# A change to a kernel

A Trainium2 kernel in raw Bass. Each change is traced through the code before it is run; then its result is given, and at the end why.

## The inputs

From the reference program:

~~~python
D_MODEL = 2048
BATCH = 1
SEQ = 256
DEPTH = 2
N_A = (DEPTH + 1) // 2
N_B = DEPTH - N_A
D_RNN = D_MODEL
LRU_BLOCK = 256
N_BLK = D_RNN // LRU_BLOCK
CONV_W = 4
LRU_C = 8.0
N_HEADS = D_MODEL // 128
NOPE_D = 128
ROPE_D = 64
QK_D = NOPE_D + ROPE_D
V_D = 128
Q_LORA = 512
KV_LORA = 512
ROPE_THETA = 10000.0
Q_BLOCK = 128
D_FF = ((8 * D_MODEL // 3 + 255) // 256) * 256
NORM_EPS = 1e-6
kernel_name = "yoco_rglru_mla_hybrid"
_drawn_inputs = setup_inputs
def setup_inputs(seed: int = 0) -> dict:
    key = jax.random.key(seed)
    ks = jax.random.split(key, 32)
    f32 = jnp.float32
    def w(k, shape, fan_in):
        return jax.random.normal(k, shape, f32) * (fan_in ** -0.5)
    def gain(k, shape):
        return 1.0 + 0.02 * jax.random.normal(k, shape, f32)
    def bias(k, shape):
        return 0.02 * jax.random.normal(k, shape, f32)
    x = jax.random.normal(ks[0], (BATCH, SEQ, D_MODEL), f32)
    offset = jax.random.randint(ks[1], (BATCH, 1), 0, 1024, dtype=jnp.int32)
    positions = offset + jnp.arange(SEQ, dtype=jnp.int32)[None, :]
    u = jax.random.uniform(ks[2], (N_A, D_RNN), f32, minval=0.9, maxval=0.999)
    a0 = u ** (1.0 / LRU_C)
    lru_lambda = jnp.log(a0) - jnp.log1p(-a0)
    return {
        "x": x,
        "positions": positions,
        "norm_mix": gain(ks[3], (DEPTH, D_MODEL)),
        "norm_ffn": gain(ks[4], (DEPTH, D_MODEL)),
        "lru_w_in": w(ks[5], (N_A, D_MODEL, 2 * D_RNN), D_MODEL),
        "lru_b_in": bias(ks[6], (N_A, 2 * D_RNN)),
        "lru_conv_w": w(ks[7], (N_A, CONV_W, D_RNN), CONV_W),
        "lru_conv_b": bias(ks[8], (N_A, D_RNN)),
        "lru_w_gate": w(ks[9], (N_A, N_BLK, LRU_BLOCK, 2 * LRU_BLOCK), LRU_BLOCK),
        "lru_b_gate": bias(ks[10], (N_A, N_BLK, 2 * LRU_BLOCK)),
        "lru_lambda": lru_lambda,
        "lru_w_out": w(ks[11], (N_A, D_RNN, D_MODEL), D_RNN),
        "lru_b_out": bias(ks[12], (N_A, D_MODEL)),
        "kv_norm_in": gain(ks[13], (D_MODEL,)),
        "w_dkv": w(ks[14], (D_MODEL, KV_LORA + ROPE_D), D_MODEL),
        "kv_latent_norm": gain(ks[15], (KV_LORA,)),
        "w_ukv": w(ks[16], (KV_LORA, N_HEADS, NOPE_D + V_D), KV_LORA),
        "k_norm": gain(ks[17], (QK_D,)),
        "w_dq": w(ks[18], (N_B, D_MODEL, Q_LORA), D_MODEL),
        "q_latent_norm": gain(ks[19], (N_B, Q_LORA)),
        "w_uq": w(ks[20], (N_B, Q_LORA, N_HEADS, QK_D), Q_LORA),
        "q_norm": gain(ks[21], (N_B, QK_D)),
        "w_o": w(ks[22], (N_B, N_HEADS * V_D, D_MODEL), N_HEADS * V_D),
        "ffn_w_in": w(ks[23], (DEPTH, D_MODEL, 2 * D_FF), D_MODEL),
        "ffn_w_out": w(ks[24], (DEPTH, D_FF, D_MODEL), D_FF),
    }
def setup_inputs(seed=0):
    import zlib
    import numpy as np
    out = dict(_drawn_inputs(seed))
    spreads = {}
    factors = {'norm_mix': 4.633,
     'norm_ffn': 2.833,
     'lru_b_gate': 8.0,
     'kv_norm_in': 8.0,
     'kv_latent_norm': 8.0,
     'k_norm': 8.0,
     'q_latent_norm': 8.0,
     'q_norm': 8.0,
     'lru_b_out': 2.974}
    for name, (base, spread) in spreads.items():
        noise = np.random.default_rng([zlib.crc32(name.encode()), seed]).standard_normal(out[name].shape)
        drawn = base * np.exp(spread * noise) if base else spread * noise
        out[name] = __import__('jax').numpy.asarray(drawn.astype(out[name].dtype))
    for name, factor in factors.items():
        out[name] = (out[name] * factor).astype(out[name].dtype)
    return out
~~~

## The kernel

This version passes the check below. Parts that the changes do not touch are left out, as marked.

~~~python
from contextlib import ExitStack
import numpy as np
import concourse.bass as bass
from concourse import mybir
F32 = mybir.dt.float32
F32R = mybir.dt.float32r
I32 = mybir.dt.int32
ALU = mybir.AluOpType
ACT = mybir.ActivationFunctionType
AX = mybir.AxisListType
P = 128
SEQ = 256
NT = SEQ // P
D = 2048
KT = D // P
FF = 5632
W = 512
KC = 4
FB = FF // W
# ... lines 20 to 32 left out
C_LOUT = C_GEL + 16
C_UP0 = C_LOUT + 16
# ... lines 35 to 38 left out
C_WO = C_PAIR + 2 * PAIRS
C_UP1 = C_WO + 16
C_DOWN1 = C_UP1 + 8 * FB
CHUNKS = C_DOWN1 + 4 * FB
DOWN_C = (C_LOUT, C_DOWN0, C_WO, C_DOWN1)
DOWN_G = (4, 2 * FB, 4, 2 * FB)
DOWN_G0 = (0, 4, 4 + 2 * FB, 8 + 2 * FB)
HI0 = {"x": 0, "lru": 16, 0: 80, 1: 96, "mix": 112, 2: 128}
LO0 = {"x": 0, 0: 16, 1: 32, "mix": 48, 2: 64}
G_MIX0, G_FFN0, G_KV, G_MIX1, G_FFN1, G_CKV, G_CQ, G_KN, G_QN = 0, 16, 32, 48, 64, 80, 84, 88, 89
ROWS_A = 90
B_IN, CONV_W, CONV_B = 0, 32, 96
# ... lines 51 to 67 stand in the diff
    return 4 * g if g < 2 else 8 + 4 * (g % 2)
TWO_PI = (6.28125, float(np.floor((2 * np.pi - 6.28125) * 2 ** 20) / 2 ** 20))
TWO_PI += (float(2 * np.pi - sum(TWO_PI)),)
PI_DOWN = 3.1415925
def build_program(nc, a, out):
    x, positions = a["x"], a["positions"]
    ctx = ExitStack()
    with ctx:
        def sb(name, shape, dt=F32, stack=ctx):
            return stack.enter_context(nc.sbuf_tensor(name, shape, dt))
        def sem(name):
            return ctx.enter_context(nc.semaphore(name))
        h = sb("h", [P, NT, D])
        act = sb("act", [P, KT, 2, SEQ], F32R)
        act_hi, act_lo = (act[:, :, part, :] for part in range(2))
        with nc.sbuf_tensor("raw", [P, 4, KC, W], F32) as raw_t:
            pass
        raw_lo_t = sb("raw_lo", [P, 4, KC, W], F32R)
        w_hi_t = sb("w_hi", [P, 4, KC, W], F32R)
        with nc.sbuf_tensor("t_raw", [P, LO_TILES, W], F32) as t_raw:
            pass
        w_lo_t = sb("w_lo", [P, LO_TILES, W], F32R)
# ... lines 90 to 97 stand in the diff
        utmp = sb("utmp", [P, 4, 260])
        ident = sb("ident", [P, P])
        mask = sb("mask", [P, 3 * P])
# ... lines 101 to 113 left out
        with nc.sbuf_tensor("feat", [P, 4 * FB, SEQ], F32) as feat:
# ... lines 115 to 133 left out
        with ExitStack() as over:
            sb("feat_0_19", [P, 20, SEQ], F32, over)
            bout = sb("bout", [P, D], F32, over)
            rows = sb("rows", [P, 3, P], F32, over)
            sp = sb("sp", [P, 6, KT], F32, over)
            diag = sb("diag", [P, NT, P], F32, over)
# ... lines 140 to 147 stand in the diff
        cq = flat[:, 5 * SEQ:5 * SEQ + NT * Q_LORA].rearrange("p (t d) -> p t d", t=NT)
        gate_in = [gtmp[:, t, :].rearrange("p (a b) -> p a b", a=2) for t in range(NT)]
        gate_in += [utmp[:, 2 * t:2 * t + 2, 0:SEQ] for t in range(NT)]
# ... lines 151 to 155 left out
        SS_X, SS_D, SS_T, RS = 0, 2, 10, 12
# ... lines 157 to 161 left out
        w0_in = [sem(f"w0_in{kk}") for kk in range(KC - 1)]
# ... lines 163 to 170 left out
        w_hi_done = sem("w_hi_done")
        w_lo_done = sem("w_lo_done")
        chunk_used = sem("chunk_used")
# ... lines 174 to 194 left out
        rstd_done = sem("rstd_done")
        ms_done = sem("ms_done")
# ... lines 197 to 231 left out
        side_copied = sem("side_copied")
# ... lines 233 to 237 left out
        g_sum = sem("g_sum")
        g_sum_hi = sem("g_sum_hi")
# ... lines 240 to 245 stand in the diff
        p1_done = sem("p1_done")
        u_step = sem("u_step")
        u_done = sem("u_done")
        c_gate = sem("c_gate")
# ... lines 250 to 309 left out
        def _(sp_):
# ... lines 311 to 390 left out
        def col(row_tile, c):
            return cols[:, row_tile, c:c + 1]
        def stat(c, n=1):
            return stats[:, c:c + n]
        gain = {"x": G_MIX0, 0: G_FFN0, 1: G_KV, "mix": G_MIX1, 2: G_FFN1}
        def hT_bank(kind, b, q):
            return ps[((4, 5), (6, 7), (0, 2), (1, 3))[b][q // 2] if kind == 1 else 2 * b + q // 2]
        def hT_psum(kind, b, q):
            return hT_bank(kind, b, q)[:, (q % 2) * SEQ:(q % 2 + 1) * SEQ]
# ... lines 400 to 419 left out
        def gate_block_done(eng, n):
            if n % 2:
                eng.wait_ge(chunk_used, C_GATE + n // 2 + 1)
            else:
                eng.wait_ge(gate_half, n // 2 + 1)
        def source_ready(eng, d, g):
            if d == 0:
                eng.wait_ge(y_done, g + 1)
            elif d == 2:
                eng.wait_ge(o_done, 2 * g + 2)
            else:
                eng.wait_ge(gT_act, g % FB + (FB * (d // 2) + 1))
        def chunk_size(n):
            if C_DKV <= n < C_DQ:
                return 2 * DKV
# ... lines 435 to 451 stand in the diff
            banks = banks_of((half + d) % 2 == 1)[0]
            return banks if d % 2 else [banks[n] for n in (0, 2, 1, 3)]
# ... lines 454 to 458 left out
        def _(act):
            A = nc.scalar
            def split(m, s, of_pair=False):
# ... lines 462 to 465 left out
                if not (isinstance(m, int) and m == 0):
                    act.wait_ge(chunk_used, 4 * m + s - 3)
                A.activation(flat_chunk(w_hi, s, size), flat_chunk(raw, s, size), ACT.Copy).then_inc(w_hi_done, 1)
            def act_tiles(kind, b):
                if kind != "x":
                    act.wait_ge(hT_mm, kind * NB + b + 1)
                for q in range(4):
                    k = 4 * b + q
                    if kind == "x":
# ... lines 475 to 484 stand in the diff
                                     ACT.Copy).then_inc(hT_copied, 1)
            def squares(d, b):
# ... lines 487 to 493 left out
            def stationary(d, g, slot):
                source_ready(act, d, g)
                if d in (1, 3):
                    act.wait_ge(chunk_used, DOWN_C[d] + (2 * g - 2 if g >= 4 else 2 * g - 6))
                elif d == 2:
                    act.wait_ge(chunk_used, C_PAIR if g < 2 else DOWN_C[d] - (g == 2))
                else:
                    act.wait_ge(chunk_used, DOWN_C[d] - 3 + g)
                A.activation(act_hi[:, slot:slot + 4, :], feat[:, 4 * (g % FB):4 * (g % FB) + 4, :],
                             ACT.Copy).then_inc(st_hi, 1)
# ... lines 504 to 509 left out
            def split_sums(m, s, q, e, tiles=UP_TILES, g_no=None):
                b21, b12 = tiles[1], tiles[2]
                first = slice(0, b21 + 1, b21)
                act.wait_ge(chunk_used, 4 * m + s - 3)
                if g_no is not None:
                    act.wait_ge(g_sum, g_no + 1)
                    j = g_no % (2 * len(DOWN_SUMS)) % 3
                    A.activation(s_hi[:, j, :, :], s_raw[:, j, :, :], ACT.Copy).then_inc(g_sum_hi, 1)
                act.wait_ge(raw_in[s], 16 * m + 16)
                A.activation(w_hi[s][:, first, :], raw[s][:, first, :], ACT.Copy)
                A.activation(w_hi[s][:, 3, :], raw[s][:, 3, :], ACT.Copy)
                act.wait_ge(t_sum, 3 * q + 1)
                A.activation(sum_hi_tiles(e)[:, 0:2, :], sum_tiles(t_raw, e)[:, 0:2, :], ACT.Copy).then_inc(sum_hi, 1)
                act.wait_ge(t_sum, 3 * q + 2)
                A.activation(w_hi[s][:, b12, :], raw[s][:, b12, :], ACT.Copy).then_inc(sum_hi, 1)
                act.wait_ge(t_sum, 3 * q + 3)
                A.activation(sum_hi_tiles(e)[:, 2, :], sum_tiles(t_raw, e)[:, 2, :], ACT.Copy).then_inc(w_hi_done, 1)
# ... lines 527 to 535 left out
            def two_pass(f):
                d = 2 * f + 1
                c0 = DOWN_C[d]
                def p1_out(n, half):
                    act.wait_ge(chunk_used, c0 + n + 1)
                    act.wait_ge(h_shared, 2 * f + half)
                    A.activation(gtmp[:, 0, :], banks_of(half == 0)[1][0][:, :], ACT.Copy).then_inc(p1_done, 1)
# ... lines 543 to 579 left out
                        squares(d, 1)
                    split((DOWN_C[d] + n + 4) // 4, n % 4)
                into_next(d, DOWN_C[d] + KT)
# ... lines 583 to 598 stand in the diff
                        if u in (3, 4) and isinstance(i, int) and i == FB - 1:
                            stationary(d + 1, u - 3, act_slot(u - 3))
# ... lines 601 to 614 stand in the diff
                    if u == 3:
                        act.wait_ge(side_done, f + 1)
                        A.activation(s_hi, side, ACT.Copy).then_inc(side_hi, 1)
                    if u == 7:
                        act.wait_ge(chunk_used, c0 + 8)
                        act.wait_ge(rstd_done, d + 1)
# ... lines 621 to 632 stand in the diff
                act.wait_ge(w0_in[kk] if kk < KC - 1 else raw_in[0], 16)
                A.activation(w_hi[0][:, kk, :], raw[0][:, kk, :],
                             ACT.Copy).then_inc(w_hi_done if kk == KC - 1 else w0_hi, 1)
            def first_tile(k):
                act.wait_ge(xT_mm, k + 1)
                A.activation(act_hi[:, k, :], xT_psum(0, k), ACT.Copy,
                             scale=col(0, gain["x"] + k)).then_inc(act_hi_done, 1)
            def half_split(s, half):
                act.wait_ge(raw_in[s] if half else half_in[s], 16)
                two = slice(2 * half, 2 * half + 2)
                A.activation(w_hi[s][:, two, :], raw[s][:, two, :],
                             ACT.Copy).then_inc(w_hi_done if half else half_hi, 1)
# ... lines 645 to 660 left out
            def rec_hi_block(n):
# ... lines 662 to 666 left out
                A.activation(rec_split[:, n % 4, 0, :, :], feat[:, 2 * n:2 * n + 2, :], ACT.Copy).then_inc(rec_hi, 1)
            for n in range(C_REC, C_GATE):
                j = n // 4
                if n == 5:
                    act.wait_ge(lam_done, 1)
                    A.activation(sp[:, 1, :], sp[:, 0, :], ACT.Exp, scale=-1.0).then_inc(lam_exp, 1)
# ... lines 673 to 696 left out
            def decay_tiles(k0):
# ... lines 698 to 703 left out
                for k in range(k0, k0 + 4):
                    A.activation(feat[:, 32 + k % 8, :], feat[:, 16 + k, :], ACT.Exp,
                                 scale=decay[:, 0, k:k + 1]).then_inc(a_done, 1)
# ... lines 707 to 710 left out
                for k in range(k0, k0 + 4):
                    A.activation(feat[:, 16 + k, :], feat[:, 16 + k, :], ACT.Tanh,
                                 scale=decay[:, 1, k:k + 1]).then_inc(tanh_done, 1)
# ... lines 714 to 743 left out
            for j in range(8):
# ... lines 745 to 750 left out
                for k in (2 * j, 2 * j + 1):
                    A.activation(act_hi[:, k, :], feat[:, k, :], ACT.Copy,
                                 scale=col(0, G_MIX1 + k)).then_inc(act_hi_done, 1)
                if j == 7:
                    act.wait_ge(rstd_done, 2)
                    act.wait_ge(act_lo_done, LO0["mix"] + 16)
                    for t in range(NT):
                        for hf in range(2):
                            A.activation(ckr[:, t, hf * HALF:(hf + 1) * HALF], ps[4 + 2 * hf + t][:, 0:HALF], ACT.Copy,
                                         scale=stat(RS + 4 + t)).then_inc(ckr_done, 1)
# ... lines 761 to 769 left out
            def latent_hi(i, g0):
                act.wait_ge(cT_mm, i + 1)
                for q in range(LT):
                    A.activation(act_hi[:, 4 * i + q, :], latent_psum(i, q), ACT.Copy,
                                 scale=col(0, g0 + q)).then_inc(c_hi, 1)
# ... lines 775 to 786 left out
            def pair(m, u, live=True, mid=True, old=True, first=False, group=None):
# ... lines 788 to 813 left out
                if mid:
                    act.wait_ge(t_mm, p)
                    A.activation(knT[:, :, :].rearrange("p e s -> p (e s)"), ps[4][:, :], ACT.Copy, scale=col(0, G_KN))
                    A.activation(qnT[:, :, :].rearrange("p e s -> p (e s)"), ps[5][:, :], ACT.Copy,
                                 scale=col(0, G_QN)).then_inc(t_act, 1)
# ... lines 819 to 829 left out
                if old:
                    act.wait_ge(o_mm, p - 1)
                    A.activation(feat[:, bass.ds(2 * p - 4, 2), :], ps[7][:, :].rearrange("p (e s) -> p e s", e=2),
                                 ACT.Copy).then_inc(o_done, 1)
# ... lines 834 to 852 left out
        def _(dve):
            V = nc.vector
            def split(m, s, of_pair=False, to=w_lo):
# ... lines 856 to 858 left out
                dve.wait_ge(w_hi_done, 4 * m + s + 1)
                V.tensor_tensor(flat_chunk(to, s, size), flat_chunk(raw, s, size),
                                flat_chunk(w_hi, s, size).bitcast(F32), ALU.subtract).then_inc(w_lo_done, 1)
            def lo_tile(k, src, g):
                return V.scalar_tensor_tensor(out=act_lo[:, k, :], in0=src, scalar=g,
                                              in1=act_hi[:, k, :].bitcast(F32), op0=ALU.mult, op1=ALU.subtract)
            def act_tiles(kind, b):
                for q in range(4):
                    k = 4 * b + q
                    if kind == "x":
                        dve.wait_ge(act_hi_done, k + 1)
                    elif q % 2 == 0:
# ... lines 871 to 891 stand in the diff
                V.tensor_tensor(t4, b12, b21, ALU.add).then_inc(t_sum, 1)
            def split_sums(m, s, q, e):
                dve.wait_ge(sum_hi, 2 * q + 1)
                V.tensor_tensor(sum_tiles(w_lo_t, e)[:, 0:2, :], sum_tiles(t_raw, e)[:, 0:2, :],
                                sum_hi_tiles(e)[:, 0:2, :].bitcast(F32), ALU.subtract)
                dve.wait_ge(sum_hi, 2 * q + 2)
                dve.wait_ge(t_sum, 3 * q + 3)
                V.tensor_tensor(flat_chunk(raw_lo, s, KC * W), flat_chunk(raw, s, KC * W),
                                flat_chunk(w_hi, s, KC * W).bitcast(F32), ALU.subtract)
                dve.wait_ge(w_hi_done, 4 * m + s + 1)
                V.tensor_tensor(sum_tiles(w_lo_t, e)[:, 2, :], sum_tiles(t_raw, e)[:, 2, :],
                                sum_hi_tiles(e)[:, 2, :].bitcast(F32), ALU.subtract).then_inc(w_lo_done, 1)
            def shared_add(shared, n_p1, n_done):
                n = 2 * n_p1
                dve.wait_ge(p1_done, n_p1 + 1)
                V.tensor_tensor(mix[:, 0, :], gtmp[:, 0, :], shared[2][:, :], ALU.add).then_inc(u_step, 1)
                dve.wait_ge(u_step, n + 1)
                V.tensor_tensor(gtmp[:, 1, :], mix[:, 0, :], shared[3][:, :], ALU.add).then_inc(u_step, 1)
                dve.wait_ge(u_step, n + 2)
                V.tensor_tensor(mix[:, 1, :], gtmp[:, 1, :], shared[1][:, :], ALU.add)
                V.tensor_tensor(mix[:, 0, :], mix[:, 0, :], shared[1][:, :], ALU.add).then_inc(u_done, 1)
                dve.wait_ge(u_done, n_done + 1)
            def down_sums(f, n):
                d, g_no = 2 * f + 1, down_sum_no(n)
                v, o, j = n % PASS_UNITS, 2 * len(DOWN_SUMS) * f + g_no, g_no % 3
                m, s = (DOWN_C[d] + n) // 4, n % 4
                dve.wait_ge(gT_act, FB * f + v // 2 + 1)
                dve.wait_ge(chunk_used, 4 * m + s - 3)
                a11, a21 = feat[:, 2 * v, 0:P], feat[:, 2 * v, P:SEQ]
                a12, a22 = feat[:, 2 * v + 1, 0:P], feat[:, 2 * v + 1, P:SEQ]
                V.tensor_tensor(s_raw[:, j, 0, :], a22, a21, ALU.subtract).then_inc(g_sum_step, 1)
                V.tensor_tensor(s_raw[:, j, 2, :], a11, a21, ALU.subtract)
                dve.wait_ge(g_sum_step, 2 * o + 1)
                V.scalar_tensor_tensor(out=s_raw[:, j, 1, :], in0=s_raw[:, j, 0, :], scalar=-1.0, in1=a11,
                                       op0=ALU.mult, op1=ALU.subtract).then_inc(g_sum_step, 1)
                dve.wait_ge(g_sum_step, 2 * o + 2)
                V.tensor_tensor(s_raw[:, j, 3, :], a12, s_raw[:, j, 1, :], ALU.add).then_inc(g_sum, 1)
                sums(m, s, down_unit_no(f, n), g_no % 2, DOWN_TILES)
# ... lines 930 to 942 left out
            def results_to_h(d, half, units):
                result = pass_banks(d, half)
# ... lines 945 to 983 left out
            def two_pass(f):
# ... lines 985 to 996 left out
                for n in range(DOWN_UNITS - 4):
# ... lines 998 to 1006 left out
                    if n + 4 < DOWN_UNITS and down_sum(n + 4):
                        down_sums(f, n + 4)
# ... lines 1009 to 1012 left out
                    into_next(d, DOWN_C[d] + DOWN_UNITS, PASS_UNITS)
            def up(f, c0, d):
# ... lines 1015 to 1029 stand in the diff
                    dve.wait_ge(chunk_used, 8 * i + (c0 + 8))
                    for t in range(NT):
                        V.tensor_tensor(gtmp[:, t, :], gtmp[:, t, :], result[2 * t][:, :], ALU.add).then_inc(c_gate, 1)
                    for t in range(NT):
                        k = V.tensor_tensor(mix[:, t, :], result[2 * t + 1][:, :], mix[:, t, :], ALU.subtract)
                    k.then_inc(r_done, 1)
                    dve.wait_ge(r_done, i + S_BLOCKS * f)
                    dve.wait_ge(silu_done, i + (FB * f + 1))
# ... lines 1038 to 1066 stand in the diff
                        V.tensor_tensor(side[:, :, 2, :], a11, a21, ALU.subtract).then_inc(u_done, 1)
                        dve.wait_ge(u_side, 2 * f + 1)
                        V.scalar_tensor_tensor(out=side[:, :, 1, :], in0=side[:, :, 0, :], scalar=-1.0, in1=a11,
                                               op0=ALU.mult, op1=ALU.subtract).then_inc(u_side, 1)
                        dve.wait_ge(u_side, 2 * f + 2)
                        V.tensor_tensor(side[:, :, 3, :], a12, side[:, :, 1, :], ALU.add).then_inc(side_done, 1)
                    if u == 4:
# ... lines 1074 to 1093 stand in the diff
                ins.then_inc(prep, 1)
                dve.wait_ge(prep, n_prep[0])
# ... lines 1096 to 1106 left out
            def columns(n, r, c0, c1, bank):
                dve.wait_ge(cols_mm, n)
                V.tensor_copy(cols[:, r, c0:c1], bank[:, c0:c1]).then_inc(cols_done, 1)
            def first_split(kk):
                if kk < KC - 1:
                    dve.wait_ge(w0_hi, kk + 1)
                else:
                    dve.wait_ge(w_hi_done, 1)
                V.tensor_tensor(w_lo[0][:, kk, :], raw[0][:, kk, :], w_hi[0][:, kk, :].bitcast(F32),
                                ALU.subtract).then_inc(w_lo_done if kk == KC - 1 else w0_lo, 1)
            def first_tile(k):
                dve.wait_ge(act_hi_done, k + 1)
                lo_tile(k, xT_psum(0, k), col(0, gain["x"] + k)).then_inc(act_lo_done, 1)
            def half_split(s, half):
                if half:
                    dve.wait_ge(w_hi_done, s + 1)
# ... lines 1123 to 1125 left out
                V.tensor_tensor(w_lo[s][:, two, :], raw[s][:, two, :], w_hi[s][:, two, :].bitcast(F32),
                                ALU.subtract).then_inc(w_lo_done if half else half_lo, 1)
# ... lines 1128 to 1421 left out
        def _(pool):
            G = nc.gpsimd
# ... lines 1424 to 1441 left out
            def rstd(ss, rs, n, width, signal):
                step(G.tensor_scalar(stat(rs, n), stat(ss, n), 1.0 / width, EPS, ALU.mult, ALU.add))
                G.tensor_tensor(stat(rs, n), stat(rs, n), minus_half[:, 0:n], ALU.pow).then_inc(signal, 1)
            pool.wait_ge(w_lo_done, 2)
# ... lines 1446 to 1450 left out
            pool.dma_start(bout[:, :], a["lru_b_out"][0:1, :].broadcast_to([P, D])).then_inc(bout_in, 16)
            pool.wait_ge(bout_in, 16)
            for t in range(NT):
                i = G.tensor_tensor(h[:, t, :], h[:, t, :], bout[:, :], ALU.add)
            i.then_inc(bout_added, 1)
            pool.wait_ge(sin_done, 1)
            for kind in range(2):
                for t in range(NT):
                    for half in range(2):
                        cut = slice(32 * half, 32 * half + 32)
                        other = slice(32 - 32 * half, 64 - 32 * half)
                        G.tensor_tensor(rope_c[:, kind, t, cut], ang[:, 7, t, :], rope_g[:, kind, cut], ALU.mult)
# ... lines 1463 to 1471 stand in the diff
            step(G.memset(qrT[0:ROPE, 1, :], 0.0))
            G.memset(stat(POOL_SLOT), 0.0).then_inc(qz_done, 1)
            pool.wait_ge(c_sq, 1)
            rstd(SS_C, RS_C, 2, KV_LORA, c_rstd)
            for t in range(NT):
                for e in range(2):
                    step(G.tensor_scalar(stat(SS_KR4 + 2 * t + e), stat(SS_KR + t), 1.0, QK * EPS, ALU.mult, ALU.add))
            pool.wait_ge(cq_sq, 2)
            rstd(SS_Q, RS_Q, 2, Q_LORA, c_rstd)
            with pool.Fori(0, PAIRS) as p:
                for n, (ss_ready, ss, more, rs, signal) in enumerate((
                        (k_ss, SS_K, SS_KR4, RS_K, k_rs), (q_ss, SS_QH, QK_EPS4, RS_QH, q_rs))):
                    pool.wait_ge(ss_ready, p + 1)
                    G.tensor_tensor(stat(rs, 4), stat(ss, 4), stat(more, 4), ALU.add).then_inc(pair_step, 1)
                    pool.wait_ge(pair_step, 4 * p + (2 * n + 1))
                    G.tensor_tensor(stat(rs, 4), stat(rs, 4), stat(INV_QK4, 4), ALU.mult).then_inc(pair_step, 1)
                    pool.wait_ge(pair_step, 4 * p + (2 * n + 2))
# ... lines 1489 to 1494 stand in the diff
            def products(outs, k, t_of, s, kk, c0, width, first, last):
                for t in range(NT):
                    hi, lo = (buf[:, k, t * P:(t + 1) * P] for buf in (act_hi, act_lo))
                    passes = ((hi, w_hi), (hi, w_lo), (lo, w_hi))
                    for n, (x_part, w_part) in enumerate(passes):
                        wp = t_of(w_part, s, kk)[:, c0:c0 + width]
                        i = T.matmul(outs[t], x_part, wp, start=first and n == 0, stop=last and n == 2)
                return i
            def chunk_rows(buf, s, kk):
                return buf[s][:, kk, :]
            def chunk(m, s, outs, k0, first, last, width=W, rows_of=chunk_rows, between=None, at=2, low_parts=0):
                pe.wait_ge(w_lo_done, 4 * m + s + 1)
# ... lines 1507 to 1512 left out
                i.then_inc(chunk_used, 1)
# ... lines 1514 to 1521 left out
            def transpose_g(n, banks):
                pe.wait_ge(g_done, n)
                for q in range(4):
                    for t in range(NT):
                        i = T.transpose(banks[q // 2][:, (q % 2) * SEQ + t * P:(q % 2) * SEQ + (t + 1) * P],
                                        gtmp[:, t, q * P:(q + 1) * P], ident[:, :])
                i.then_inc(gT_mm, 1)
# ... lines 1529 to 1534 left out
            def plain_unit(s, k0, result, first, last, ks=(0, 1), tiles=UP_TILES, lo=raw_lo, halves=(0, 1)):
                for kk in ks:
                    for t in range(NT):
                        for half in halves:
                            w = tuple(buf[s][:, tiles[2 * half + kk], :] for buf in (w_hi, lo))
                            i = product(result[2 * t + half], x_tile(k0 + kk, t), w, first and kk == 0,
                                        last and kk == 1)
                return i
# ... lines 1543 to 1551 left out
            def sum_unit(s, e, j, k0, result, shared, first, last, gT_needed, tiles=UP_TILES):
                own = [tuple(buf[s][:, n, :] for buf in (w_hi, raw_lo)) for n in tiles]
                t1, t3, t4 = ((sum_hi_tiles(e)[:, n, :], sum_tiles(w_lo_t, e)[:, n, :]) for n in range(3))
                s1, s2, s3, s4 = ((s_hi[:, j, r, :], s_lo[:, j, r, :]) for r in range(4))
                b11, b21, t2, b22 = own
                product(result[0], x_tile(k0 + 1, 0), b21, False, False)
                product(result[2], x_tile(k0 + 1, 1), t4, False, False)
                product(result[1], s4, b22, False, False)
                product(shared[2], s2, t2, first, last)
                product(shared[3], s3, t3, first, last)
                if first:
                    pe.wait_ge(gT_act, gT_needed)
# ... lines 1564 to 1583 stand in the diff
                        e.then_inc(chunk_used, 1)
                for u in range(8):
                    pe.wait_ge(act_lo_done, LO0[d] + max(8, 2 * u + 2))
                    pe.wait_ge(w_lo_done, c0 + u + 1)
# ... lines 1588 to 1596 stand in the diff
                for n in units:
                    if half == 0:
                        pe.wait_ge(w_lo_done, DOWN_C[d] + n + 1)
                    i = plain_unit(n, tile_of(d, 0, n), pass_banks(d, 0), n == 0, False, tiles=DOWN_TILES, lo=w_lo, halves=(half,))
                    if half:
                        i.then_inc(chunk_used, 1)
            def projection_unit(d, n, between=None):
                half, v = divmod(n, KT // 2)
                s, k0, result = n % 4, tile_of(d, half, v), pass_banks(d, half)
# ... lines 1606 to 1612 left out
                pe.wait_ge(w_lo_done, DOWN_C[d] + n + 1)
# ... lines 1614 to 1624 left out
                i.then_inc(chunk_used, 1)
# ... lines 1626 to 1628 left out
            def two_pass(f):
                d = 2 * f + 1
                for n in range(DOWN_UNITS):
                    half, v = divmod(n, PASS_UNITS)
                    result, shared = banks_of(half == 0)
                    s, k0 = n % 4, act_slot(n // 2) + 2 * (n % 2)
                    if v == 0:
                        pe.wait_ge(u_done, (FB + 2) * f + FB + half)
# ... lines 1637 to 1868 left out
def kernel(**inputs):
# ... lines 1870 to 1880 left out
    result = run_bass_kernel_spmd(nc, [feeds], core_ids=[0])
    return result.results[0]["out"]
~~~

## The check

Each version is built for the chip and then run in the instruction-level simulator with its race detector on. The run must end, and the outputs must be finite and agree with the reference within bounds. A version can fail by a data race, a semaphore race, a deadlock, NaN or inf, wrong values, a read of memory that it has not written, or a refusal by the build. The simulator fills memory that was never written with NaN and refuses most reads of bytes that still belong to an earlier tile.

## Change 1, to the kernel above

~~~diff
--- before.py
+++ after.py
@@ -51,17 +51,24 @@
 ROWS_B = 112
 B_GATE, LAM = 0, 32
 ROWS_C = 48
-LO_TILES = 18
 LO_AT = (0, 10, 6, 14)
 SIDE_AT = 12
-S_UNITS = (2, 4, 6)
+UP_SUMS = ((2, 3, 5, 6), (2, 3, 5, 6))
+UP_PLACE = ({2: 0, 3: 1, 5: 0, 6: 1}, {2: 0, 3: 1, 5: 0, 6: 1})
+SIDE_UNITS = (2, 3, 5, 6)
+SIDES = len(SIDE_UNITS)
+LO_TILES = SIDE_AT + 2 * SIDES
+FIRST_SUM, LAST_SUM = 2, 6
 S_BLOCKS = FB - 1
 PASS_UNITS = 2 * FB
 DOWN_UNITS = 2 * PASS_UNITS
 DOWN_SUMS = (2, 5, 7, 10, 12, 15, 17)
 UP_TILES, DOWN_TILES = (0, 1, 2, 3), (0, 2, 1, 3)
 SUM_BLOCKS = S_BLOCKS + 2
-SUMS = len(S_UNITS) * S_BLOCKS + 2 * len(DOWN_SUMS)
+POOL_UNITS = 2 * (FB - 2)
+TWO_BLOCKS = len(UP_SUMS[0]) + len(UP_SUMS[1])
+UP_TOTAL = TWO_BLOCKS * S_BLOCKS // 2
+SUMS = UP_TOTAL + 2 * len(DOWN_SUMS)
 def wo_slot(g):
     return (4 * g + 8) % KT
 def act_slot(g):
@@ -90,8 +97,8 @@
         raw, raw_lo, w_hi = ([t[:, s, :, :] for s in range(4)] for t in (raw_t, raw_lo_t, w_hi_t))
         w_lo = [w_lo_t[:, LO_AT[s]:LO_AT[s] + KC, :] for s in range(4)]
         def side_tiles(t, r):
-            return t[:, SIDE_AT + 3 * r:SIDE_AT + 3 * r + 3, :].rearrange("p a n -> p (a n)").rearrange(
-                "p (j r c) -> p j r c", j=3, r=4)
+            return t[:, SIDE_AT + SIDES * r:SIDE_AT + SIDES * (r + 1), :].rearrange("p a n -> p (a n)").rearrange(
+                "p (j r c) -> p j r c", j=SIDES, r=4)
         s_hi, s_lo = side_tiles(w_lo_t, 0), side_tiles(w_lo_t, 1)
         s_raw = side_tiles(t_raw, 1)
         gtmp = sb("gtmp", [P, NT, W])
@@ -140,8 +147,9 @@
             ones = sb("ones", [P, P], F32, over)
         feat = sb("feat_all", [P, 4 * FB, SEQ])
         flat = feat[:, :, :].rearrange("p a b -> p (a b)")
-        side_a = feat[:, 32:38, :].rearrange("p (j k) s -> p j k s", j=3)
-        side = feat[:, 38:44, :].rearrange("p a s -> p (a s)").rearrange("p (j r c) -> p j r c", j=3, r=4)
+        side_a = feat[:, 44 - 4 * SIDES:44 - 2 * SIDES, :].rearrange("p (j k) s -> p j k s", j=SIDES)
+        side = feat[:, 44 - 2 * SIDES:44, :].rearrange("p a s -> p (a s)").rearrange(
+            "p (j r c) -> p j r c", j=SIDES, r=4)
         mix = utmp[:, :, :].rearrange("p a b -> p (a b)")[:, 0:2 * W].rearrange("p (t w) -> p t w", t=NT)
         xn = flat[:, 0:NT * D].rearrange("p (t d) -> p t d", t=NT)
         ckr = flat[:, 0:NT * DKV].rearrange("p (t d) -> p t d", t=NT)
@@ -240,6 +248,7 @@
         g_sum_lo = sem("g_sum_lo")
         bank_done = sem("bank_done")
         h_shared = sem("h_shared")
+        pool_lo = sem("pool_lo")
         out_ready = sem("out_ready")
         t_sum = sem("t_sum")
         sum_hi = sem("sum_hi")
@@ -435,17 +444,27 @@
             return KC * 2 * QK if C_PAIR <= n < C_WO and n % 2 else KC * W
         def flat_chunk(buf, s, size):
             return buf[s].rearrange("p k n -> p (k n)")[:, 0:size]
-        def is_sum(i, u):
-            return u in S_UNITS and not (isinstance(i, int) and i in (0, FB))
-        def unit_no(f, i, u):
-            return 3 * i + (SUMS * f - 3 + S_UNITS.index(u))
+        def block_after(at):
+            return (0, 0) if at is None else (at[0], 1) if at[1] == 0 else (at[0] + 1, 0)
+        def place_user(par, u):
+            same = [v for v in UP_SUMS[par] if u - 4 < v < u and UP_PLACE[par][v] == UP_PLACE[par][u]]
+            return same[-1] if same else None
+        def is_sum(at, u):
+            return at is not None and u in UP_SUMS[at[1]]
+        def unit_no(f, at, u):
+            j, par = at
+            return TWO_BLOCKS * j + (SUMS * f + par * len(UP_SUMS[0]) + UP_SUMS[par].index(u))
+        def odd_tiles(buf, s):
+            return buf[s][:, 1:KC:2, :]
+        def pool_lo_needed(f, i, u):
+            return 2 * i + (POOL_UNITS * f + u - 3)
         def down_sum(n):
             return n % PASS_UNITS in DOWN_SUMS
         def down_sum_no(n):
             half, v = divmod(n, PASS_UNITS)
             return len(DOWN_SUMS) * half + DOWN_SUMS.index(v)
         def down_unit_no(f, n):
-            return SUMS * f + 3 * S_BLOCKS + down_sum_no(n)
+            return SUMS * f + UP_TOTAL + down_sum_no(n)
         def banks_of(odd):
             return (ps[4:8], ps[0:4]) if odd else (ps[0:4], ps[4:8])
         def pass_banks(d, half):
@@ -475,10 +494,10 @@
                         act.wait_ge(xT_mm, k + 1)
                     A.activation(act_hi[:, k, :], xT_psum(b, q) if kind == "x" else hT_psum(kind, b, q), ACT.Copy,
                                  scale=col(0, gain[kind] + k)).then_inc(act_hi_done, 1)
-                    if kind in (0, 2) and b and q == 1:
+                    if kind in (0, 2) and q % 2 and k // 2 in SIDE_UNITS:
                         for n in range(2):
-                            i = A.activation(side_a[:, b - 1, n, :], hT_psum(kind, b, n), ACT.Copy,
-                                             scale=col(0, gain[kind] + 4 * b + n))
+                            i = A.activation(side_a[:, SIDE_UNITS.index(k // 2), n, :], hT_psum(kind, b, q - 1 + n),
+                                             ACT.Copy, scale=col(0, gain[kind] + k - 1 + n))
                         i.then_inc(side_copied, 1)
                     if kind == 1 and q % 2:
                         A.activation(feat[:, k - 1:k + 1, :].rearrange("p a b -> p (a b)"), hT_bank(1, b, q)[:, :],
@@ -583,16 +602,19 @@
             def up(f, c0, d):
                 def silu(t, src):
                     return A.activation(gtmp[:, t, :], src, ACT.Silu, scale=stat(RS + 2 * (d + 1) + t))
-                def following(i, u):
-                    i, u = i + u // 4, (u + 4) % 8
+                def following(i, at, u):
+                    if u >= 4:
+                        i, at = i + 1, block_after(at)
+                    u = (u + 4) % 8
                     if isinstance(i, int) and i == FB:
                         down_split(f, u)
-                    elif is_sum(i, u):
-                        split_sums(2 * i + ((c0 + u) // 4), u % 4, unit_no(f, i, u), u % 4 // 2)
+                    elif is_sum(at, u):
+                        split_sums(2 * i + ((c0 + u) // 4), u % 4, unit_no(f, at, u), UP_PLACE[at[1]][u])
                     else:
                         split(2 * i + ((c0 + u) // 4), u % 4)
-                def body(i, odd):
-                    result, shared = banks_of(odd)
+                def body(j, par):
+                    i, at = 2 * j + (1 + par), (j, par)
+                    result, shared = banks_of(par == 0)
                     for u in range(8):
                         if u == 0:
                             gT_out(i - 1, i + FB * f, shared[0:2])
@@ -601,14 +623,14 @@
                         if u == 6:
                             act.wait_ge(chunk_used, 8 * i + (c0 + 7))
                             A.activation(gtmp[:, 0, :], shared[0][:, :], ACT.Copy).then_inc(p1_done, 1)
-                            following(i, 5)
+                            following(i, at, 5)
                         if u == 7:
                             for t in range(NT):
                                 act.wait_ge(c_gate, 2 * i + (2 * S_BLOCKS * f - 1 + t))
                                 k = silu(t, gtmp[:, t, :])
                             k.then_inc(silu_done, 1)
                         if u != 5:
-                            following(i, u)
+                            following(i, at, u)
                 for u in range(8):
                     if u == 1:
                         act_tiles(d, 3)
@@ -621,12 +643,12 @@
                         for t in range(NT):
                             k = silu(t, ps[2 * t][:, :])
                         k.then_inc(silu_done, 1)
-                    following(0, u)
+                    following(0, None, u)
                 with act.Fori(0, S_BLOCKS // 2 - 1) as j:
-                    body(2 * j + 1, True)
-                    body(2 * j + 2, False)
-                body(FB - 2, True)
-                body(FB - 1, False)
+                    body(j, 0)
+                    body(j, 1)
+                body(S_BLOCKS // 2 - 1, 0)
+                body(S_BLOCKS // 2 - 1, 1)
             dst, src = vec_loads[0]
             act.dma_start(dst, src, allow_slow_non_contiguous=True).then_inc(vec_in, 16)
             def first_split(kk):
@@ -871,21 +893,24 @@
                         dve.wait_ge(act_hi_done, HI0[kind] + k + 2)
                         if kind == 1:
                             dve.wait_ge(hT_copied, k // 2 + 1)
-                        elif b and q == 0:
-                            dve.wait_ge(side_copied, 3 * (kind // 2) + b)
+                        elif k // 2 in SIDE_UNITS:
+                            dve.wait_ge(side_copied, SIDES * (kind // 2) + SIDE_UNITS.index(k // 2) + 1)
                     lo_tile(k, xT_psum(b, q) if kind == "x" else hT_psum(kind, b, q),
                             col(0, gain[kind] + k)).then_inc(act_lo_done, 1)
             def stationary(g, slot, n):
                 dve.wait_ge(st_hi, n)
                 V.tensor_tensor(act_lo[:, slot:slot + 4, :], feat[:, 4 * (g % FB):4 * (g % FB) + 4, :],
                                 act_hi[:, slot:slot + 4, :].bitcast(F32), ALU.subtract).then_inc(st_lo, 1)
-            def sums(m, s, q, e, tiles=UP_TILES):
-                b11, b21, b12, b22 = (raw[s][:, n, :] for n in tiles)
+            def sums(m, s, q, e, tiles=UP_TILES, behind=None):
+                _, b21, b12, b22 = (raw[s][:, n, :] for n in tiles)
                 dve.wait_ge(raw_in[s], 16 * m + 16)
                 dve.wait_ge(chunk_used, 4 * m + s - 3)
+                if behind is not None:
+                    dve.wait_ge(chunk_used, behind)
                 t13, t4 = sum_tiles(t_raw, e)[:, 0:2, :], sum_tiles(t_raw, e)[:, 2, :]
-                V.tensor_tensor(t13[:, 0, :], b11, b12, ALU.add)
-                V.tensor_tensor(t13[:, 1, :], b12, b22, ALU.add).then_inc(t_sum, 1)
+                first = raw[s][:, tiles[0]:tiles[2] + 1:tiles[2] - tiles[0], :]
+                second = raw[s][:, tiles[2]:tiles[3] + 1:tiles[3] - tiles[2], :]
+                V.tensor_tensor(t13, first, second, ALU.add).then_inc(t_sum, 1)
                 dve.wait_ge(t_sum, 3 * q + 1)
                 V.tensor_tensor(b12, t13[:, 0, :], b22, ALU.add).then_inc(t_sum, 1)
                 dve.wait_ge(t_sum, 3 * q + 2)
@@ -1015,15 +1040,23 @@
                 def gated(t, src):
                     return V.scalar_tensor_tensor(out=gtmp[:, t, :], in0=src, scalar=stat(RS + 2 * (d + 1) + t),
                                                   in1=gtmp[:, t, :], op0=ALU.mult, op1=ALU.mult)
-                def following(i, u):
-                    i, u = i + u // 4, (u + 4) % 8
+                def following(i, at, u):
+                    if u >= 4:
+                        i, at = i + 1, block_after(at)
+                    u = (u + 4) % 8
                     m, s = 2 * i + ((c0 + u) // 4), u % 4
                     if isinstance(i, int) and i == FB:
                         down_split(f, u)
-                    elif is_sum(i, u):
-                        if u != S_UNITS[0]:
-                            sums(m, s, unit_no(f, i, u), s // 2)
-                        split_sums(m, s, unit_no(f, i, u), s // 2)
+                    elif u < 2 and not (isinstance(i, int) and i == 1):
+                        dve.wait_ge(w_hi_done, 4 * m + s + 1)
+                        V.tensor_tensor(raw_lo[s][:, 0:KC:2, :], raw[s][:, 0:KC:2, :],
+                                        w_hi[s][:, 0:KC:2, :].bitcast(F32), ALU.subtract).then_inc(w_lo_done, 1)
+                    elif is_sum(at, u):
+                        if u != FIRST_SUM:
+                            before = place_user(at[1], u)
+                            sums(m, s, unit_no(f, at, u), UP_PLACE[at[1]][u],
+                                 behind=None if before is None else 8 * i + (c0 + before + 1))
+                        split_sums(m, s, unit_no(f, at, u), UP_PLACE[at[1]][u])
                     else:
                         split(m, s, to=raw_lo)
                 def result_out(i, result):
@@ -1038,29 +1071,32 @@
                     for t in range(NT):
                         k = gated(t, mix[:, t, :])
                     k.then_inc(g_done, 1)
-                def body(i, odd):
-                    result, shared = banks_of(odd)
+                def body(j, par):
+                    i, at = 2 * j + (1 + par), (j, par)
+                    result, shared = banks_of(par == 0)
                     for u in range(8):
                         if u in (3, 4) and isinstance(i, int) and i == FB - 1:
                             stationary(u - 3, act_slot(u - 3), DOWN_G0[d + 1] + u - 2)
                         if u == 6:
                             shared_add(shared, i + (SUM_BLOCKS * f - 1), i + (FB + 2) * f)
-                            following(i, 5)
+                            following(i, at, 5)
                             if isinstance(i, int) and i == FB - 1:
-                                down_sums(f, S_UNITS[0])
+                                down_sums(f, DOWN_SUMS[0])
                             else:
-                                sums(2 * i + (c0 // 4 + 2), 2, unit_no(f, i + 1, 2), 1)
+                                after = block_after(at)
+                                sums(2 * i + (c0 // 4 + 2), 2, unit_no(f, after, FIRST_SUM),
+                                     UP_PLACE[after[1]][FIRST_SUM])
                             continue
                         if u == 7:
                             result_out(i, result)
-                            following(i, 6)
+                            following(i, at, 6)
                         if u != 5:
-                            following(i, u)
+                            following(i, at, u)
                 for u in range(8):
                     if u == 1:
                         act_tiles(d, 3)
                     if u == 2:
-                        dve.wait_ge(side_copied, 3 * f + 3)
+                        dve.wait_ge(side_copied, SIDES * (f + 1))
                         a11, a21 = side_a[:, :, 0, 0:P], side_a[:, :, 0, P:SEQ]
                         a12, a22 = side_a[:, :, 1, 0:P], side_a[:, :, 1, P:SEQ]
                         V.tensor_tensor(side[:, :, 0, :], a22, a21, ALU.subtract).then_inc(u_side, 1)
@@ -1074,20 +1110,20 @@
                         dve.wait_ge(side_hi, f + 1)
                         V.tensor_tensor(s_lo, side, s_hi.bitcast(F32), ALU.subtract).then_inc(side_lo, 1)
                     if u == 6:
-                        sums(c0 // 4 + 2, 2, unit_no(f, 1, 2), 1)
+                        sums(c0 // 4 + 2, 2, unit_no(f, (0, 0), FIRST_SUM), UP_PLACE[0][FIRST_SUM])
                         continue
                     if u == 7:
                         dve.wait_ge(chunk_used, c0 + 8)
                         dve.wait_ge(silu_done, FB * f + 1)
                         gated(0, ps[1][:, :])
                         gated(1, ps[3][:, :]).then_inc(g_done, 1)
-                        following(0, 6)
-                    following(0, u)
+                        following(0, None, 6)
+                    following(0, None, u)
                 with dve.Fori(0, S_BLOCKS // 2 - 1) as j:
-                    body(2 * j + 1, True)
-                    body(2 * j + 2, False)
-                body(FB - 2, True)
-                body(FB - 1, False)
+                    body(j, 0)
+                    body(j, 1)
+                body(S_BLOCKS // 2 - 1, 0)
+                body(S_BLOCKS // 2 - 1, 1)
             n_prep = [0]
             def step(ins):
                 n_prep[0] += 1
@@ -1463,9 +1499,21 @@
                         i = G.tensor_tensor(rope_s[:, kind, t, cut], ang[:, 6 - half, t, :], rope_g[:, kind, other],
                                             ALU.mult)
             i.then_inc(rope_done, 1)
-            for d in (0, 1):
-                pool.wait_ge(ms_done, d + 1)
-                rstd(SS_T, RS + 2 * (d + 1), 2, D, rstd_done)
+            def low_halves(f, c0):
+                with pool.Fori(1, FB - 1) as i:
+                    for u in range(2):
+                        pool.wait_ge(w_hi_done, 8 * i + (c0 + 8 + u + 1))
+                        if u == 0:
+                            pool.wait_ge(p1_done, i + SUM_BLOCKS * f)
+                        else:
+                            pool.wait_ge(c_gate, 2 * i + (2 * S_BLOCKS * f - 1))
+                        G.tensor_tensor(odd_tiles(raw_lo, u), odd_tiles(raw, u), odd_tiles(w_hi, u).bitcast(F32),
+                                        ALU.subtract).then_inc(pool_lo, 1)
+            pool.wait_ge(ms_done, 1)
+            rstd(SS_T, RS + 2, 2, D, rstd_done)
+            low_halves(0, C_UP0)
+            pool.wait_ge(ms_done, 2)
+            rstd(SS_T, RS + 4, 2, D, rstd_done)
             pool.wait_ge(st_lo, DOWN_G0[2])
             pool.wait_ge(rstd_done, 2)
             step(G.memset(qrT[ROPE:P, 0, :], 0.0))
@@ -1489,6 +1537,7 @@
                     G.tensor_tensor(stat(rs, 4), stat(rs, 4), minus_half[:, 0:4], ALU.pow).then_inc(signal, 1)
             pool.wait_ge(ms_done, 3)
             rstd(SS_T, RS + 6, 2, D, rstd_done)
+            low_halves(1, C_UP1)
         @block.tensor
         def _(pe):
             T = nc.tensor
@@ -1564,20 +1613,24 @@
                 product(shared[0], x_tile(k0, 0), b11, first, last)
                 return product(shared[1], s1, t1, first, last)
             def up(f, c0, d):
-                def body(i, odd):
-                    result, shared = banks_of(odd)
+                def body(j, par):
+                    i, at = 2 * j + (1 + par), (j, par)
+                    result, shared = banks_of(par == 0)
                     for u in range(8):
                         if u == 0:
                             pe.wait_ge(u_done, i + (FB + 2) * f)
-                        if u == S_UNITS[0]:
+                        if u == FIRST_SUM:
                             pe.wait_ge(side_lo, f + 1)
                         pe.wait_ge(w_lo_done, 8 * i + (c0 + u + 1))
-                        if u in S_UNITS:
-                            e = sum_unit(u % 4, u % 4 // 2, S_UNITS.index(u), 2 * u, result, shared,
-                                         u == S_UNITS[0], u == S_UNITS[-1], i + FB * f)
-                        elif u == 1:
-                            plain_unit(u, 2 * u, result, False, False, (0,))
-                            transpose_g(i + FB * f, shared[0:2])
+                        if u in UP_SUMS[par]:
+                            e = sum_unit(u % 4, UP_PLACE[par][u], SIDE_UNITS.index(u), 2 * u, result, shared,
+                                         u == FIRST_SUM, u == LAST_SUM, i + FB * f)
+                        elif u < 2:
+                            plain_unit(u, 2 * u, result, u == 0, False, (0,))
+                            if u == 1:
+                                transpose_g(i + FB * f, shared[0:2])
+                            if not (isinstance(i, int) and i == 1):
+                                pe.wait_ge(pool_lo, pool_lo_needed(f, i, u))
                             e = plain_unit(u, 2 * u, result, False, False, (1,))
                         else:
                             e = plain_unit(u % 4, 2 * u, result, u == 0, u == 7)
@@ -1588,9 +1641,11 @@
                     plain_unit(u % 4, 2 * u, ps[0:4], u == 0, u == 7).then_inc(chunk_used, 1)
                     if u < 2:
                         transpose_h(d, 2 + u)
-                with pe.Fori(0, S_BLOCKS // 2) as j:
-                    body(2 * j + 1, True)
-                    body(2 * j + 2, False)
+                body(0, 0)
+                body(0, 1)
+                with pe.Fori(1, S_BLOCKS // 2) as j:
+                    body(j, 0)
+                    body(j, 1)
             def tile_of(d, half, v):
                 return (2 * v + 8) % KT if d == 2 and half == 0 else 2 * v
             def half_units(d, half, units=(0, 1)):
~~~

### Trace

**Step 1. The hunks in order.**
- Constants: S_UNITS (2,4,6) becomes UP_SUMS (2,3,5,6) for both parities. UP_PLACE gives 2→0, 3→1, 5→0, 6→1. LO_TILES goes 18→20, UP_TOTAL = 8·10/2 = 40, SUMS = 54, POOL_UNITS = 18.
- `side_tiles`: s_hi is w_lo_t tiles 12..15. s_lo and s_raw are tiles 16..19.
- `side_a` is feat 28..35 and `side` is feat 36..43.
- New semaphore pool_lo.
- Helpers `block_after`, `place_user`, `unit_no`, `pool_lo_needed`.
- ACT: side copies by k//2, and loops over (j, par).
- DVE: side_copied waits, merged `t13`, a `behind` wait, and even-tile subtraction for units 0 and 1.
- Pool: `low_halves` and a reordered rstd.
- PE: kk=1 of units 0 and 1 waits on pool_lo, and the first two blocks are peeled.

**Step 2. Shapes and space.** Four side tiles hold 4·512 = 2048 elements = j4·r4·c128, and feat 36..43 holds 8·256 = 2048, so the views are exact. w_lo grows by 2·2048 = 4096 bytes. Printed bytes per partition: h 16384, act 32768, raw_lo 32768, w_hi 32768, w_lo 40960, gtmp 4096, utmp 4160, ident 512, mask 1536, feat 45056. They sum to 211008. The Trainium skill's SBUF page leaves about 208 KiB after a 16 KiB descriptor scratch; with a scratch of that size about 1,800 bytes would remain for lines 101 to 113. Those lines are left out and hold at least `cols` and `stats`, and possibly the rope tables. The total cannot be formed. This stays an open risk.

**Step 3. Side copies.** ACT's condition `q % 2 and k // 2 in SIDE_UNITS` fires at k = 5, 7, 11, 13. It reads `hT_psum(kind, b, q - 1 + n)`, which is tiles k-1 and k, with the matching gain columns. DVE waits at k = 4, 6, 10, 12 for side_copied 1, 2, 3, 4 (plus 4 for kind 2). Does DVE read a bank while ACT still reads it? Its even-q waits `act_hi_done, HI0[kind] + k + 2` and side_copied cover all ACT reads of that two-tile bank. Bank release follows DVE's later act_lo_done. The last copy comes in `act_tiles(d, 3)`, before the wait `SIDES * (f + 1)`. Clean.

**Step 4. New feat tiles 28..31.** Could older data there still be wanted? The copies follow transposes of h, which follow a projection that contracts over all of y (or o). gT first reaches feat 28 when block 7's result is copied, in block 8. By then ACT has waited `side_done`, which follows every read of side_a. No printed read crosses this.

**Step 5. Numbering.** ACT, DVE and PE walk i = 2j+1+par. Block 1 is at=(0,0), reached through `block_after(None)`. Block 1 unit 2 has q=0, unit 6 has q=3. Block 2 starts at 4, and block 10 is at=(4,1), ending at 39. Down starts at UP_TOTAL = 40, and f=1 starts at 54. DVE calls `sums` in the order 2,3,5,6, with unit 2 of the next block prepared at u == 6, before `split_sums`. The t_sum counts 3q+1..3 therefore stay consecutive.

**Step 6. Sum places.** Is a place overwritten while PE still reads it?
- Unit 5 reuses unit 2's place. The base wait is chunk_used 8i+c0+2, and `behind` makes it 8i+c0+3, past unit 2.
- Unit 6 gets `behind` 8i+c0+4, past unit 3.
- Next block's unit 2 waits for 8i+c0+7, past unit 5.
- Next block's unit 3 waits for 8i+c0+8, past unit 6.
- Down n=2 (place 0) waits DOWN_C-1, which is past units 5 and 6. It writes s_raw tile 16, last read by unit 2. Down n=5 (place 1) waits DOWN_C+2.

ACT's writes to sum_hi come after t_sum, so they inherit these waits.

**Step 7. Merged add.** UP tiles: `first` is raw[0:3:2] = tiles 0,2 and `second` is raw[2:4:1] = 2,3. DOWN tiles (0,2,1,3): `first` is 0,1 and `second` is 1,3. Both equal b11+b12 and b12+b22. The b12 overwrite still waits `3 * q + 1`, now raised by the one merged instruction.

**Step 8. Pool half of units 0 and 1.** Pool's i runs 1..9 and serves blocks 2..10. Its wait `8 * i + (c0 + 8 + u + 1)` is exactly that unit's w_hi_done count. pool_lo ends at 18 per f. PE needs 2i+18f+u-3: block 2 wants 1 and 2, block 6 wants 9 and 10, block 10 wants 17 and 18, and f=1 block 2 wants 19. Block 1 is exempt on PE, and DVE's `i == 1` branch does the full `split` there. In DVE's dynamic loop the next block is 2j+2 or 2j+3, never 1.

Do the tiles match? PE kk=0 reads tiles 0 and 2, which DVE writes before w_lo_done. kk=1 reads 1 and 3, which Pool writes. `raw` and `raw_lo` share an address, so this is an in-place subtraction over disjoint tiles. Operands are SBUF at partition 0, with no PSUM, so GpSimd may take them.

**Step 9. Reuse after Pool reads.** ACT rewrites w_hi[s] after chunk_used of the slot's previous chunk. PE raises that count only after `pe.wait_ge(pool_lo, ...)` and the kk=1 matmuls. The DMA refill waits are in omitted lines. Since raw_lo occupies the raw bytes, a refill gated on chunk_used inherits the same order.

**Step 10. Progress.** Pool waits p1_done i+12f, raised by ACT in block i after unit 6. It then waits c_gate 2i+20f-1, the first increment of block i's `result_out`, which needs only unit 7 of block i. Neither depends on PE's unit 0 or 1 of the next block. DVE's `behind` wait for unit 5 needs PE unit 2. That unit's data were finished in the previous block, and its gT_act comes from ACT's u == 0, which waits only for transposes placed before the pool_lo wait of unit 1. ACT's unit 2 `split_sums` needs t_sum from DVE's u == 6, issued before `result_out`. No cycle appears. The second rstd follows `low_halves(0)`, and its ms_done 2 arrives after the first FFN.

**Step 11. PE accumulation.** Unit 0 starts with `u == 0` and only on kk=0, and the second call passes False. The shared sums open at unit 2 and close at unit 6, with unit 4 touching result banks only. ACT reads shared[0] after chunk_used 8i+c0+7, past unit 6. The side index 0..3 matches the copied order.

**Step 12. Weighing.** Counts, places and bank order all close. The riskiest new access is Pool's in-place subtraction on raw_lo. It is closed by `pe.wait_ge(pool_lo, pool_lo_needed(f, i, u))` before kk=1. The remaining doubt is the 4096-byte growth against allocations that are not printed, which would surface first as a build refusal. The printed lines show no fault, so a pass is expected, with space as the main threat.

Verdict before the run: it passes the check (chance of passing: 66 in 100).

### Result

The version passed the check.

## Why change 1 passed

A near version failed with a data race:

~~~text
RaceCondition: Single-core race (core 0)
WRITE(t_raw) without proper synchronization with prior op READ(w_lo) which is PE instruction #1938, but this WRITE is only synchronized with PE instructions through #1918.
Prior Instruction I-8587 :  PE Matmult out=[dt.float32@bank1_set:[[512, 128], [1, 512]]] in=[dt.float32r@w_lo_set:[[10240, 128], [1, 512]], dt.float32r@w_lo_set+6144:[[10240, 128], [1, 128]]] start_tensor_calc=False stop_tensor_calc=False tile_size=(128, 128) tile_position=(0, 0) 
[cut]
~~~

From that version to this one:

~~~diff
--- before.py
+++ after.py
@@ -447,4 +447,7 @@
         def block_after(at):
             return (0, 0) if at is None else (at[0], 1) if at[1] == 0 else (at[0] + 1, 0)
+        def place_user(par, u):
+            same = [v for v in UP_SUMS[par] if u - 4 < v < u and UP_PLACE[par][v] == UP_PLACE[par][u]]
+            return same[-1] if same else None
         def is_sum(at, u):
             return at is not None and u in UP_SUMS[at[1]]
@@ -899,8 +902,10 @@
                 V.tensor_tensor(act_lo[:, slot:slot + 4, :], feat[:, 4 * (g % FB):4 * (g % FB) + 4, :],
                                 act_hi[:, slot:slot + 4, :].bitcast(F32), ALU.subtract).then_inc(st_lo, 1)
-            def sums(m, s, q, e, tiles=UP_TILES):
+            def sums(m, s, q, e, tiles=UP_TILES, behind=None):
                 _, b21, b12, b22 = (raw[s][:, n, :] for n in tiles)
                 dve.wait_ge(raw_in[s], 16 * m + 16)
                 dve.wait_ge(chunk_used, 4 * m + s - 3)
+                if behind is not None:
+                    dve.wait_ge(chunk_used, behind)
                 t13, t4 = sum_tiles(t_raw, e)[:, 0:2, :], sum_tiles(t_raw, e)[:, 2, :]
                 first = raw[s][:, tiles[0]:tiles[2] + 1:tiles[2] - tiles[0], :]
@@ -1049,5 +1054,7 @@
                     elif is_sum(at, u):
                         if u != FIRST_SUM:
-                            sums(m, s, unit_no(f, at, u), UP_PLACE[at[1]][u])
+                            before = place_user(at[1], u)
+                            sums(m, s, unit_no(f, at, u), UP_PLACE[at[1]][u],
+                                 behind=None if before is None else 8 * i + (c0 + before + 1))
                         split_sums(m, s, unit_no(f, at, u), UP_PLACE[at[1]][u])
                     else:
~~~

The riskiest spot is the reuse of a sum place three units later. `UP_PLACE` gives units 2 and 5 place 0, units 3 and 6 place 1. The base wait in `sums`, `4 * m + s - 3`, covers only the chunk four earlier: for unit 5 it is 8i+c0+2, which ends with unit 1. PE may then still be reading unit 2's tiles in `w_lo_t`, whose bytes `t_raw` shares. `behind` raises the wait to 8i+c0+3 for unit 5 and 8i+c0+4 for unit 6, past units 2 and 3.

The near version lacked exactly this. Its message names a `t_raw` write against a PE read with stationary operand at `w_lo_set+6144`: tile 12, so `s_hi` with j=0, r=0. Into bank1 that fits `product(shared[1], s1, t1, first, last)` of unit 2 in a par-0 block. The printed part of the message does not name the writer, but the lines that differ delay only the `sums` of units 5 and 6, and of these only unit 5 shares unit 2's place.

In the old kernel units 2, 4 and 6 used place `s // 2`: 1, 0, 1. Reuse was at least four units apart, so the base wait sufficed. The rule comes from the code and the message: a sum place is rewritten for a later unit only after a wait that counts its last PE reader's `chunk_used`. The simulator pass does not settle the chip; not run there.

The trace in hindsight. The forecast was right. Step 6 decided it: it asked for each place's last reader and closed units 5 and 6 with `behind` at 8i+c0+3 and 8i+c0+4, the lines the near version lacked. Step 10's "needs only unit 7 of block i" counts PE's units alone: DVE reaches `result_out` after `following(i, at, 5)`, which waits for ACT's high split of the next block's unit 1. The result settles step 2's open doubt: the 4096 added bytes fit beside the unprinted allocations. Step 4's order of h after y, step 9's refill waits, and step 10's `gT_out` and `ms_done` rest on left-out lines; only step 9 says so. The run showed no race or hang there.

To carry over. When a change alters which units share a scratch place, recompute the reuse distance for each pair and check that the writer's wait counts past the last reader, since a fixed four-slot wait does not cover a reuse three units apart.
